# A change to a kernel

A Trainium2 kernel in raw Bass. Each change is traced through the code before it is run; then its result is given, and at the end why.

## The inputs

From the reference program:

~~~python
D_MODEL = 1024
BATCH = 1
SEQ = 512
DEPTH = 2
GRID_W = 64
CTX_LEN = 256
HEAD_DIM = 64
N_HEADS_TOTAL = D_MODEL // HEAD_DIM
A_HEADS = N_HEADS_TOTAL // 2
A_KV_HEADS = A_HEADS // 4
A_REP = A_HEADS // A_KV_HEADS
B_HEADS = N_HEADS_TOTAL // 4
C_HEADS = N_HEADS_TOTAL // 4
DIFF_DIM = HEAD_DIM // 2
WIN_H_MAX = 8
WIN_W = 16
Q_BLOCK = 128
FFN_DIM = ((8 * D_MODEL // 3 + 127) // 128) * 128
ROPE_THETA = 10000.0
EPS = 1e-6
IN_SIZES = (A_HEADS * HEAD_DIM, A_KV_HEADS * HEAD_DIM, A_KV_HEADS * HEAD_DIM,
            B_HEADS * HEAD_DIM, B_HEADS * HEAD_DIM, B_HEADS * HEAD_DIM,
            C_HEADS * HEAD_DIM, C_HEADS * HEAD_DIM, C_HEADS * HEAD_DIM)
IN_COLS = A_HEADS * HEAD_DIM + 2 * A_KV_HEADS * HEAD_DIM + 3 * B_HEADS * HEAD_DIM + 3 * C_HEADS * HEAD_DIM
CHUNK = 64
QBLOCK = 128
MIX_WIDTH = D_MODEL
CONV_WIDTH = MIX_WIDTH // 4
CONV_K = 3
ATT_WIDTH = (MIX_WIDTH - CONV_WIDTH) // 2
DSA_HEADS = ATT_WIDTH // HEAD_DIM
ROPE_DIM = HEAD_DIM // 4
def setup_inputs(seed=0):
    out = dict(first_inputs(seed))
    for name, value in second_inputs(seed + 1).items():
        if name != "x":
            out[name + "_2"] = value
    return out
def setup_inputs(seed=0):
    import zlib
    import numpy as np
    out = dict(_drawn_inputs(seed))
    spreads = {}
    factors = {'b_ada': 3.048,
     'g_norm1': 8.0,
     'gq_a': 8.0,
     'gk_a': 8.0,
     'gq_b': 8.0,
     'gk_b': 8.0,
     'rpb_b': 8.0,
     'gq_c': 8.0,
     'gk_c': 8.0,
     'lambda_q1': 8.0,
     'lambda_k1': 8.0,
     'lambda_q2': 8.0,
     'lambda_k2': 6.825,
     'g_subln': 21.672,
     'g_norm2': 8.0,
     'conv_b': 8.0,
     'rel_bias_2': 3.241}
    for name, (base, spread) in spreads.items():
        noise = np.random.default_rng([zlib.crc32(name.encode()), seed]).standard_normal(out[name].shape)
        drawn = base * np.exp(spread * noise) if base else spread * noise
        out[name] = __import__('jax').numpy.asarray(drawn.astype(out[name].dtype))
    for name, factor in factors.items():
        out[name] = (out[name] * factor).astype(out[name].dtype)
    return out
~~~

## The kernel

This version passes the check below. Parts that the changes do not touch are left out, as marked.

~~~python
import math
from contextlib import ExitStack
import numpy as np
import concourse.bass as bass
from concourse import mybir
F32 = mybir.dt.float32
F32R = mybir.dt.float32r
I32 = mybir.dt.int32
ALU = mybir.AluOpType
ACT = mybir.ActivationFunctionType
AX = mybir.AxisListType
P = 128
D = 1024
KT = D // P
SEQ = 512
CTX = 256
# ... lines 17 to 21 left out
B_HEADS = 4
# ... lines 23 to 45 left out
def constant_arrays():
    i = np.arange(P)
    eye = (i[:, None] == i[None, :]).astype(np.float32)
    mean = np.full((P, P), 1.0 / D, np.float32)
# ... lines 50 to 71 left out
    pack = np.concatenate([eye, eye[::-1], blk64, blk32, pair, half_d, half_i, causal, window, freq, head, mean[:, :1]], axis=1)
# ... lines 73 to 84 left out
PCOL, NPARAM = param_columns()
NGRP = -(-NPARAM // P)
GAINS = ("gq_a", "gk_a", "gq_b", "gk_b", "gq_c", "gk_c", "g_subln")
def weight_chunks():
# ... lines 89 to 97 left out
    for l in range(DEPTH):
# ... lines 99 to 106 left out
        for s in streams(l):
            for step in ffn_steps(GROUPS_1, 2):
                if step[0] == "up":
                    _, g, j, part = step
# ... lines 111 to 146 left out
TOKENS = {"x": SEQ, "c": CTX}
# ... lines 148 to 181 left out
    before = [m for m in range(j) if m % 2 == j % 2 and ("blk" in tiles[m] or is_value(tiles[m]))]
# ... lines 183 to 208 left out
def build(nc, A, out, counts):
# ... lines 210 to 215 left out
    def mark(name, key, by=1):
        totals[name] = totals.get(name, 0) + by
        assert (name, key) not in marked, (name, key)
        marked.add((name, key))
        counts[name, key] = totals[name]
        return sems[name], by
    def at(name, key):
        if strict:
            return sems[name], counts[name, key]
        return sems[name], counts.get((name, key), 1)
    marked = set()
    strict = bool(counts)
# ... lines 228 to 233 stand in the diff
        HL = sb("h_lo", [P, KT, SEQ], F32R)
        RAW = sb("w_raw", [P, NRAW, KT, P])
        WH = sb("w_hi", [P, NSPLIT, KT, P], F32R)
        WL = sb("w_lo", [P, NSPLIT, KT, P], F32R)
        ACC = sb("acc", [P, SEQ])
        RSTD = sb("rstd", [P, SEQ])
        WORK = sb("work", [P, 4 * 768])
        PACK = sb("const_sb", [P, 8 * P + 64 + 2 + 6 + 1])
        PRM = sb("params", [P, NGRP, P])
# ... lines 243 to 255 left out
        SUBS = sb("sub_stats", [P, 2, 8])
        TOP8 = sb("top8", [P, 8])
# ... lines 258 to 263 stand in the diff
        FREQ = PACK[:, 8 * P + 64:8 * P + 66]
        HEAD_SCALE = PACK[:, 8 * P + 66:8 * P + 72]
        MEAN = PACK[:, 8 * P + 72:8 * P + 73]
        BLK = (BLK64, BLK32)
        SQ = [WORK[:, 512 * i:512 * i + 512] for i in range(2)]
        TMP = [WORK[:, 1024 + 512 * i:1536 + 512 * i] for i in range(2)]
        SQ4 = SQ + TMP
        MEMN = WORK[:, 0:2 * D].rearrange("p (i c) -> p i c", i=2)
# ... lines 272 to 277 stand in the diff
        def prm_range(name, i, n):
            c = PCOL[name][0] + i
# ... lines 280 to 308 stand in the diff
        TBK = sb("rel_bias_t", [P, 6, 256], where=ph)
        DMASK = sb("sel_mask", [P, 4, SEQ], where=ph)
        PT2 = sb("probs_t_2", [P, 2, 8 * P], where=ph)
        FFN_BYTES = 4 * SEQ * (4 * 8 + 2 * 3)
        MIX_BYTES = 4 * ((19 + 4) * SEQ + 4 * 384 + 4 * P + 6 * 256 + 2 * 8 * P)
        sb("gap", [P, (FFN_BYTES - MIX_BYTES) // 4], where=ph)
# ... lines 315 to 320 stand in the diff
        MH = sb("mem_hi", [P, KT, MEM], F32R, where=ph)
        ML = sb("mem_lo", [P, KT, MEM], F32R, where=ph)
# ... lines 323 to 328 stand in the diff
        REL_PAD = nc.dram_tensor("rel_pad", (12, 384), F32).ap()
        for i in range(NRAW):
# ... lines 331 to 339 stand in the diff
                     "group_turned", "pt_copied_act", "pt_copied_dve", "pv_done", "o_step", "o_squared", "sub_sum", "sub_taken", "sub_rstd", "sub_spread",
                     "sub_std", "sub_normed", "o_hi", "o_lo", "resid", "mid_ready", "conv_step", "silu_ready", "prod_ready", "hid_hi",
# ... lines 342 to 345 left out
        ROW_VIEWS = {"b_ada": A["b_ada"].rearrange("l (r p) -> (l r) p", p=P),
# ... lines 347 to 352 left out
        def row_pieces(name):
            c0, n = PCOL[name]
            view = ROW_VIEWS[name] if name in ROW_VIEWS else A[name].rearrange("l (r p) -> (l r) p", p=P)
# ... lines 356 to 362 stand in the diff
            return slot.rearrange("p k c -> p (k c)").rearrange("p (k n) -> p k n", n=4 * P)
        @block.sync
        def _(sp):
            def rest_of_rows():
                for name in PCOL:
                    if name not in FIRST_ROWS + ("gains",):
                        for a, to, view in row_pieces(name):
                            sp.dma_start(to, view).then_inc(*mark("rows_in", (name, a), 16))
                for i, name in enumerate(("lambda_q1", "lambda_k1", "lambda_q2", "lambda_k2")):
                    for l in range(DEPTH):
                        sp.dma_start(LAMV[:, l, i, :], A[name][l:l + 1, :].broadcast_to([P, 32])).then_inc(
                            *mark("lam_in", "last" if (i, l) == (3, DEPTH - 1) else (name, l), 16))
                sp.dma_start(RELC[:, :], bass.AP(A["rel_reversed"].tensor, 0, [[0, P], [REL_SIZE, 12]]),
                             allow_slow_non_contiguous=True).then_inc(*mark("rows_in", "rel_const", 16))
            for i in range(4):
                if i == 3:
                    sp.wait_ge(*at("turned", "first_rows"))
# ... lines 380 to 382 left out
            def table(l, n):
# ... lines 384 to 388 left out
                if n < 4:
                    sp.dma_start(ROPE[:, n, :], A["const_rope"][:, n, :]).then_inc(*mark("rope_in", (l, n), 16))
# ... lines 391 to 393 left out
                part, h = (n - 4) // B_HEADS, (n - 4) % B_HEADS
# ... lines 395 to 401 left out
            for c, (name, layer, k0, nk, pieces) in enumerate(CHUNKS):
                if c - 1 in tables:
                    table(*tables[c - 1])
                if c == rel[6]:
                    sp.wait_ge(*at("zeroed", "rows"))
                    sp.dma_start(RELR[:, 127:127 + REL_SIZE], A["rel_reversed"].rearrange("l h r -> (l h) r")).then_inc(
                        *mark("rel_in", "last", 16))
                if c == rel[20]:
                    sp.wait_ge(*at("zeroed", "rel"))
                    sp.dma_start(REL_PAD[:, :], RELR[:, :]).then_inc(*mark("rel_written", "last", 16))
                if c >= NRAW:
                    sp.wait_ge(*at("w_used" if CHUNKS[c - NRAW][0] == "w_ada" else "w_lo", c - NRAW))
# ... lines 414 to 438 left out
        def lin_bank(i):
            return i % 4
# ... lines 441 to 446 stand in the diff
        def rms_bank(S):
            return 2 if S[0] == "n1" else 6
        def rms_sums(S):
            if S[0] == "n1" and S[2] == 0:
                return PS[:, int(S[1] == "c"), 0:TOKENS[S[1]] // P]
            return PS[:, rms_bank(S), 0:TOKENS[S[1]] // P]
# ... lines 453 to 458 left out
        def attention_plan_1(stream, layer):
            nt = TOKENS[stream] // P
# ... lines 461 to 643 left out
        def _(pool):
# ... lines 645 to 649 left out
            def own(name, key, ins):
                ins.then_inc(*mark(name, key))
                pool.wait_ge(*at(name, key))
# ... lines 653 to 667 left out
            for c, (name, _, _, nk, _) in enumerate(CHUNKS):
# ... lines 669 to 680 left out
                pool.wait_ge(*at("w_hi", c))
# ... lines 682 to 685 left out
                m.then_inc(*mark("w_lo", c))
        @block.tensor
        def _(pe):
# ... lines 689 to 700 left out
            def weights(c):
                w = (WH[:, c % NSPLIT], WL[:, c % NSPLIT])
                pe.wait_ge(*at("w_lo", c))
# ... lines 704 to 709 left out
            def first_tiles(cs, T, normed):
                ws = [weights(c) for c in cs[:2]]
                for k in range(KT):
# ... lines 713 to 718 left out
                    for i, w in enumerate(ws):
                        m = pe.matmul(PS[:, lin_bank(i), 0:T], w[0][:, k, :], HL[:, k, 0:T], start=False, stop=k == KT - 1)
                        if k == KT - 1:
                            m.then_inc(*mark("w_used", cs[i]))
            def turn_in(S, ns):
                for i in ns:
                    for half in range(2):
# ... lines 726 to 729 left out
                        for k in range(4):
                            m = pe.transpose(PS[:, b, k * P:(k + 1) * P], rows[:, i, (4 * half + k) * P:(4 * half + k + 1) * P],
                                             IDENT)
                        m.then_inc(*mark("turned", (S, 2 * i + half)))
            def keep_busy(n, bank):
                for _ in range(n):
                    pe.matmul(PS[:, bank, :], IDENT, PACK[:, 0:4 * P], start=True, stop=True)
            def tok_sum(parts, n, bank, col):
                for _, signal in parts:
                    pe.wait_ge(*signal)
                for t in range(n):
                    for i, (sums, _) in enumerate(parts):
# ... lines 742 to 751 stand in the diff
                parts = [(ACC, at("sum_step", (S, KT - 2))), (SQ4[(KT - 1) % 4], at("sq_ready", (S, KT - 1)))]
                if whole_sum(S):
                    parts = [(ACC, at("sum_step", (S, "total")))]
                bank = rms_bank(S)
                if S[0] == "n1" and S[2] == 0:
                    bank = int(S[1] == "c")
                    pe.wait_ge(*at("turned_taken", ("in", 11)))
# ... lines 759 to 765 stand in the diff
                pe.wait_ge(*at("resid", (S, 0 if ln[0] != "ln3" else KT * (len(GROUPS_2) - 1))))
                pe.matmul(PS[:, ln_bank(ln) + 2, :], MEAN.broadcast_to([P, P]), XT[:, 0, :], start=True, stop=True).then_inc(*mark("shift_done", ln))
# ... lines 768 to 771 left out
            def turn_values(S, j, T):
                for t in range(T // P):
                    m = pe.transpose(PS[:, 4 + j % 2, t * P:(t + 1) * P], SQ[j % 2][:, t * P:(t + 1) * P], IDENT)
                m.then_inc(*mark("v_turned", (S, j)))
            def ada_product(bank, w, nk, done, j, last):
                for k in range(nk):
                    g = 32 * (k + done) % P
                    m = pe.matmul(PS[g:g + 2, bank, :], SILU[:, j + k, :], w(k), start=j + k < 4, stop=j + k >= last - 4)
                return m
            def ada(S, i, before):
                for l, b, j in ada_beside(S, i):
                    c, = IDS["ada", l, b, j]
                    pe.wait_ge(*at(f"w_loaded{c % NRAW}", c))
                    if j == 0 and before:
                        pe.wait_ge(*at("ada_rows", before[-1]))
                    w = wide(RAW[:, c % NRAW])
                    ada_product(7, lambda k: w[:, k, :], 2, 2 * j, 2 * j, KT).then_inc(*mark("w_used", c))
# ... lines 789 to 870 left out
            def attend(att, before=(), before_turn=(), before_value=(), beside=None):
                S, steps, turns, groups, PTt = att["S"], att["steps"], att["turns"], att["groups"], att["PT"]
                depth = 1 if att["wide"] or beside is not None else 2
                ada_rows = []
# ... lines 875 to 879 left out
                for i in range(len(steps) + 4):
                    if i < len(steps):
# ... lines 882 to 884 left out
                        for lo in range(0, st["nk"], 512):
                            hi = min(lo + 512, st["nk"])
# ... lines 887 to 907 left out
                    turned = turns[att["after"][i - 1]] if i - 1 in att["after"] else None
                    def turn(fills):
                        for b, a, chunks, _ in fills:
                            bank_free(b)
                            for n, (lane, kt) in enumerate(chunks):
                                j, part = turned["parts"][lane]
# ... lines 914 to 969 left out
                    for block in ada_last(S, i - 1):
                        b = att["ada_bank"][block]
                        pe.wait_ge(*at("ada_rows", block))
                        bank_free(b)
                        ada_turn(AROW, lambda n: PS[:, turn_bank(b), 2 * n:2 * n + 2]).then_inc(*mark("ada_turned", block))
# ... lines 975 to 1011 left out
                            before_last()
            def layer_norm(S, mem_tiles=None):
# ... lines 1014 to 1033 stand in the diff
                    keep_busy(3, b)
            def first_turn(b):
                pe.wait_ge(*at("ada_rows", (0, b)))
                ada_turn(FIRST_ROW, lambda n: PS[:, 4, 8 * b + 2 * n:8 * b + 2 * n + 2]).then_inc(*mark("first_turned", b))
# ... lines 1038 to 1045 stand in the diff
            def first_block(b):
                pe.wait_ge(*at(f"ada_in{b}", "first"))
                ada_product(4 + b, lambda k: WA[:, b, k, :], KT, 0, 0, KT).then_inc(*mark("first_used", b))
            first_block(0)
            pe.wait_ge(*at("x_in", 3))
            turn_in("in", range(4))
            pe.wait_ge(*at("ctx_in", 5))
# ... lines 1053 to 1060 left out
            first_turn(2)
            first_turn(3)
            def late_params():
# ... lines 1064 to 1073 stand in the diff
                    project(("qkv", s, l), qkv_tiles(s, l), IDS["qkv", s, l], TOKENS[s], {0: PAIR, 2: PAIR}, ("n1", s, l))
                for s in streams(l):
                    att = attention_plan_1(s, l)
# ... lines 1077 to 1087 left out
                    else:
                        out_proj(("out", s, l), IDS["out", s, l], TOKENS[s], att, other=("out", "x", l) if s == "c" else None)
                    if s == streams(l)[-1]:
                        rms_stat(("n2", s, l), 2)
                def turn_mem():
                    pe.wait_ge(*at("mem_in", "last"))
# ... lines 1094 to 1100 left out
            for l in range(DEPTH):
# ... lines 1102 to 1132 left out
                def mem_tiles(ns):
# ... lines 1134 to 1157 left out
            for i in (0, 2, 4, 6, 1, 3, 5, 7):
                for k in range(4):
                    if i < 2:
                        pe.wait_ge(*at("x_ready", (("ln3", DEPTH - 1), 4 * i + k)))
                    m = pe.transpose(PS[:, OUT_BANK[i], k * P:(k + 1) * P], XT[:, 4 * (i % 2) + k, i // 2 * P:(i // 2 + 1) * P],
                                     IDENT)
                m.then_inc(*mark("out_turned", i))
        @block.scalar
        def _(act):
            def split(c):
                nk = CHUNKS[c][3]
                act.wait_ge(*at(f"w_loaded{c % NRAW}", c))
                if c >= NSPLIT:
                    act.wait_ge(*at("w_used", c - NSPLIT))
                nc.scalar.activation(WH[:, c % NSPLIT, 0:nk, :], RAW[:, c % NRAW, 0:nk, :], ACT.Copy).then_inc(
                    *mark("w_hi", c))
            def gain_rows():
                for l in range(DEPTH):
# ... lines 1176 to 1182 stand in the diff
            def split_ahead(c):
                if c + AHEAD < len(CHUNKS) and CHUNKS[c + AHEAD][0] != "w_ada" and c not in split_early:
                    split(c + AHEAD)
# ... lines 1186 to 1193 left out
            def square(S, tile, k, ready):
                act.wait_ge(*ready)
                if k >= 4:
                    act.wait_ge(*at("sum_step", (S, max(k - 4, 1))))
                nc.scalar.activation(SQ4[k % 4][:, 0:tile.shape[1]], tile, ACT.Square).then_inc(*mark("sq_ready", (S, k)))
            def rms_std(S):
                act.wait_ge(*at("stat_done", S))
                nc.scalar.activation(tok(S), rms_sums(S), ACT.Sqrt, bias=EPSC[:, 0:1]).then_inc(
# ... lines 1202 to 1208 left out
            def project(S, tiles, cs, T, dst, off, beside=lambda i, half: None):
                n = len(tiles)
                for i in range(n + 1):
                    beside(i - 1, 0)
                    if i < n:
# ... lines 1214 to 1217 left out
                        act.wait_ge(*at("w_used", cs[i]))
# ... lines 1219 to 1225 left out
                        to = SQ[i % 2][:, 0:T] if is_value(t) else dst[:, t["slot"], off:off + T]
                        nc.scalar.activation(to, ps, ACT.Copy, scale=t.get("scale", 1.0)).then_inc(
# ... lines 1228 to 1236 left out
            def beside_residual(S, down, n, T, x, rms=None, ln=None, first=None):
                def one(k):
# ... lines 1239 to 1242 left out
                    if first is not None:
                        act.wait_ge(*at("resid", (S, down + k)))
                        nc.scalar.activation(HH[:, k, :], x[:, k, :], ACT.Copy).then_inc(*mark("h_hi", (first, k)))
# ... lines 1246 to 1269 left out
            def attend(att, beside=None):
# ... lines 1271 to 1282 left out
                ada_rows = []
# ... lines 1284 to 1350 left out
            def ffn(S, cs, T, l, groups, parts, x, rms=None, ln=None, first=None):
# ... lines 1352 to 1370 left out
                for n, step in enumerate(steps):
# ... lines 1372 to 1378 left out
                    q, part = up // parts, up % parts
                    act.wait_ge(*at("w_used", cs[n]))
# ... lines 1381 to 1405 left out
            def layer_norm(S, cs=None, evict=None, first=None):
# ... lines 1407 to 1411 left out
                act.wait_ge(*at("tok_var", S))
                nc.scalar.activation(LN_STD, LN_VAR, ACT.Sqrt, bias=EPSC[:, 1:2]).then_inc(*mark("tok_std", S))
# ... lines 1414 to 1416 left out
                for k in range(KT):
# ... lines 1418 to 1422 left out
                    if S != ("ln3", DEPTH - 1):
                        nc.scalar.activation(HH[:, k, :], XT[:, k, :], ACT.Identity, bias=b, scale=g).then_inc(
                            *mark("h_hi", (S, k)))
                    nc.scalar.activation(XT[:, k, :], XT[:, k, :], ACT.Identity, bias=b, scale=g).then_inc(
                        *mark("x_ready", (S, k)))
            act.dma_start(PACK[:, :], A["const_pack"]).then_inc(*mark("consts_in", "pack", 16))
            act.wait_ge(*at("zeroed", "prows"))
            pieces = [piece for name in FIRST_ROWS for piece in row_pieces(name)]
            for n, (a, to, view) in enumerate(pieces):
                act.dma_start(to, view).then_inc(*mark("first_rows_in", "last" if n == len(pieces) - 1 else a, 16))
            for i in range(6):
                src = A["x"][0, i * P:(i + 1) * P, :] if i < 4 else A["ctx"][0, (i - 4) * P:(i - 3) * P, :]
                act.dma_start(XN[:, i, :], src).then_inc(*mark("x_in" if i < 4 else "ctx_in", i, 16))
            act.wait_ge(*at("zeroed", "rpb"))
            act.dma_start(RPBR[:, 48:79], A["rpb_b"].rearrange("l h a b -> (l h a) b")).then_inc(*mark("bias_in", "rpb", 16))
            act.wait_ge(*at("turned_taken", "first_rows"))
            c0 = PCOL["c"][0] % P
# ... lines 1440 to 1445 stand in the diff
                if b:
                    act.wait_ge(*at("first_turned", b - 1))
                nc.scalar.activation(FIRST_ROW, PS[:, 4 + b, :], ACT.Copy).then_inc(*mark("ada_rows", (0, b)))
            def first_squares(s):
                S, x = ("n1", s, 0), XT if s == "x" else CT
                for k in range(KT):
                    if s == "c" and k < 4:
                        m = KT - 4 + k
                        act.wait_ge(*at("sum_step", (("n1", "x", 0), m if m < KT - 1 else "total")))
                    square(S, x[:, k, 0:TOKENS[s]], k, at("turned_taken", ("in", 7 if s == "x" else 11)))
# ... lines 1456 to 1465 left out
            for l in range(DEPTH):
                for s in ("c", "x"):
# ... lines 1468 to 1470 left out
                    if (s, l) == ("c", 0):
                        act.wait_ge(*at("bias_in", "rpb"))
                        act.dma_start(RPB_PAD, RPBR[:, :].unsqueeze(1).broadcast_to([120, 64, P])).then_inc(
# ... lines 1474 to 1485 left out
                for s in streams(l):
                    norm(("n2", s, l), TOKENS[s], lambda k: MOD[:, l, 24 + k, int(s == "c"):int(s == "c") + 1],
                         IDS["ffn", s, l][0])
                    if l == DEPTH - 1:
# ... lines 1490 to 1493 left out
                        act.dma_start(POSI, A["positions_2"][0:1, :].broadcast_to([P, SEQ])).then_inc(
# ... lines 1495 to 1497 left out
            for l in range(DEPTH):
# ... lines 1499 to 1514 left out
                nc.scalar.activation(MH[:, :, :], CT[:, :, :], ACT.Copy).then_inc(*mark("mem_hi_made", l))
                out_proj(("mix_out", l), IDS["mix_out", l], SEQ, XT, ln=("ln1", l))
                def evict(n):
                    act.wait_ge(*at("w_used", IDS[kv][n]))
                    if n >= KT + 2:
                        act.wait_ge(*at("v_turned", (kv, n - 2)))
                    nc.scalar.activation(MK[:, n, :] if n < KT else SQ[n % 2][:, 0:MEM], PS[:, lin_bank(n), 0:MEM],
                                         ACT.Copy).then_inc(*mark("raw_copied", (kv, n)))
# ... lines 1523 to 1527 left out
                for n in range(KT):
                    split_ahead(IDS["mem_q", l][n])
                    act.wait_ge(*at("w_used", IDS["mem_q", l][n]))
                    nc.scalar.activation(MQ[:, n, :], PS[:, lin_bank(n), :], ACT.Copy, scale=1.0 / 16).then_inc(
# ... lines 1532 to 1537 left out
            for i in (0, 2, 4, 6, 1, 3, 5, 7):
                act.wait_ge(*at("out_turned", i))
                nc.scalar.activation(OUTS[:, i // 2, 512 * (i % 2):512 * (i % 2) + 512], PS[:, OUT_BANK[i], :], ACT.Copy).then_inc(
# ... lines 1541 to 1547 left out
        def _(dve):
            def own(name, key, ins):
                ins.then_inc(*mark(name, key))
                dve.wait_ge(*at(name, key))
            def lo(name, key, out_ap, full, hi):
                nc.vector.tensor_tensor(out_ap, full, hi.bitcast(F32), ALU.subtract).then_inc(*mark(name, key))
            def add_square(S, k, T, total):
                if k == 0 or k == KT - 1 and not (len(S) == 3 and whole_sum(S)):
                    return
                for m in ((0, 1) if k == 1 else (k,)):
# ... lines 1558 to 1566 stand in the diff
                        dve.wait_ge(*at("turned", (S, 2 * i + half)))
                        d, t = dst(i)
                        nc.vector.tensor_copy(d[:, 4 * half:4 * half + 4, t * P:(t + 1) * P],
                                              PS[:, (2 * i + half) % 4, :].rearrange("p (k c) -> p k c", c=P)).then_inc(
                                                  *mark("turned_taken", (S, 2 * i + half)))
            def norm(S, src, T, gain, bias):
                dve.wait_ge(*at("rstd_spread", S))
                for k in range(KT + 1):
                    if k < KT:
                        if k >= 2:
                            dve.wait_ge(*at("h_lo", (S, k - 2)))
                        nc.vector.scalar_tensor_tensor(TMP[k % 2][:, 0:T], src[:, k, 0:T], gain(k), PS[:, 7, 0:T],
                                                       ALU.mult, ALU.mult).then_inc(*mark("norm_mid", (S, k)))
                    if k:
                        j = k - 1
                        dve.wait_ge(*at("h_hi", (S, j)))
                        nc.vector.scalar_tensor_tensor(HL[:, j, 0:T], TMP[j % 2][:, 0:T], bias(j),
                                                       HH[:, j, 0:T].bitcast(F32), ALU.add, ALU.subtract).then_inc(
                                                           *mark("h_lo", (S, j)))
            def project(S, tiles, cs, T, dst, off, tables, v_dst, beside=lambda i, half: None):
                n = len(tiles)
                rotated = []
                for i in range(n + 2):
                    beside(i - 1, 0)
                    j = i - 1
                    if 0 <= j < n and "blk" in tiles[j]:
# ... lines 1593 to 1598 left out
                        nc.vector.scalar_tensor_tensor(q, q, HG[:, S[2], t["gain"]:t["gain"] + 1], r, ALU.mult,
                                                       ALU.mult).then_inc(*mark("qk_step", (S, j, "norm")))
                    j = i - 2
                    if 0 <= j < n and tiles[j]["kind"] == "qk" and tiles[j]["rope"] is not None:
# ... lines 1603 to 1612 left out
                        nc.vector.tensor_tensor(r, PS[:, 6 + j % 2, 0:T], tables[:, t["rope"] + 1, 0:T], ALU.mult).then_inc(
# ... lines 1614 to 1622 left out
            def residual(S, n, c, ps, k, T, x, gate, scale, prev=None):
                dve.wait_ge(*at("w_used", c))
# ... lines 1625 to 1647 left out
                    own("shifted", (ln, m), nc.vector.scalar_tensor_tensor(
                        x[:, m, :], PS[:, ln_bank(ln) + 2, :], -float(KT), x[:, m, :], ALU.mult, ALU.add))
                add_square((ln, "var"), k - 1, T, RSTD)
                if k < KT - 1:
                    own("sum_step", ((ln, "mean"), k), nc.vector.tensor_tensor(
                        ACC[:, :], x[:, 0, :] if k == 1 else ACC[:, :], x[:, k, :], ALU.add))
# ... lines 1654 to 1781 left out
            def angle(i):
# ... lines 1783 to 1785 left out
                shift = 0.0 if i % 2 else math.pi / 2
# ... lines 1787 to 1798 left out
            def ffn(S, cs, T, l, groups, parts, x, gate, rms=None, ln=None, first=None, before_last=None):
                total = sum(n for _, n in groups)
                place = [(g, j) for g, (_, n) in enumerate(groups) for j in range(n)]
                def product(q):
                    if parts == 2:
                        dve.wait_ge(*at("silu_ready", (S, q)))
                        nc.vector.tensor_tensor(mid(MG, q, T), mid(MG, q, T), mid(MU, q, T),
                                                ALU.mult).then_inc(*mark("prod_ready", (S, q)))
                    else:
# ... lines 1808 to 1810 left out
                        nc.vector.tensor_tensor(mid(MG, q, T), mid(MU, q, T), mid(MU, q, T),
                                                ALU.mult).then_inc(*mark("prod_ready", (S, q)))
# ... lines 1813 to 1817 left out
                for n, step in enumerate(ffn_steps(groups, parts)):
# ... lines 1819 to 1830 left out
                    if S == ("ffn", "x", 0) and up == 2:
                        nc.vector.memset(RELR[:, :], 0.0).then_inc(*mark("zeroed", "rows"))
# ... lines 1833 to 1836 left out
                    q, part = up // parts, up % parts
                    if parts == 2:
# ... lines 1839 to 1844 left out
                        nc.vector.scalar_tensor_tensor(
                            m[:, 0:T - 1], ps[:, 1:T], prm("conv_w", i + 4 * FT), m[:, 0:T - 1],
                            ALU.mult, ALU.add).then_inc(*mark("conv_step", (S, up, "after")))
                        if part == 1:
# ... lines 1849 to 1860 left out
                        if q == total - 1:
                            hidden_lo(q)
# ... lines 1863 to 1875 stand in the diff
                        lo("h_lo", (S, k), HL[:, k, :], XT[:, k, :], HH[:, k, :])
                dve.wait_ge(*at("rstd_spread", S))
                for k in range(KT):
                    own("norm_step", (S, k), nc.vector.tensor_tensor(XT[:, k, :], XT[:, k, :], PS[:, b + 2, :], ALU.mult))
                    if k == 0:
                        dve.wait_ge(*at("mean_spread", S))
                    nc.vector.tensor_tensor(XT[:, k, :], XT[:, k, :], PS[:, b + 3, :], ALU.subtract).then_inc(
                        *mark("norm_mid", (S, k)))
                    if k >= 2:
# ... lines 1885 to 1891 stand in the diff
            nc.vector.memset(EPSC[:, 1:2], LN_EPS).then_inc(*mark("zeroed", "ln_eps"))
            dve.wait_ge(*at("turned", "first_rows"))
            c0 = PCOL["c"][0] % P
            nc.vector.tensor_copy(PRM[:, 0, :], PS[:, 3, 0:P]).then_inc(*mark("param_step", "first_rows"))
            nc.vector.tensor_copy(PRM[:, PCOL["c"][0] // P, c0:c0 + 16], PS[:, 3, P + c0:P + c0 + 16]).then_inc(
                *mark("turned_taken", "first_rows"))
            dve.wait_ge(*at("consts_in", "pack"))
            own("param_step", "sel", nc.vector.tensor_tensor(SEL[:, :], IDENT[:, 0:2], IDENT[:, 32:34], ALU.add))
            for g in (64, 96):
                own("param_step", ("sel", g), nc.vector.tensor_tensor(SEL[:, :], SEL[:, :], IDENT[:, g:g + 2], ALU.add))
            def late_params():
                dve.wait_ge(*at("turned", "params"))
                own("param_step", "prm", nc.vector.tensor_copy(PRM[:, 1:NGRP, :], PS[:, 6, 0:(NGRP - 1) * P].rearrange(
                    "p (g c) -> p g c", c=P)))
                src = prm_range("gains", 0, 2 * len(GAINS)).rearrange("p (l i) -> p l i", i=len(GAINS))[:, :, 0:6]
                own("param_step", "hg", nc.vector.tensor_tensor(
                    HG[:, :, 0:6], src, HEAD_SCALE.unsqueeze(1).broadcast_to([P, 2, 6]), ALU.mult))
            def lam_sums():
                prod = WORK[:, 2048 + 2 * P:2048 + 3 * P].rearrange("p (l a d) -> p l a d", l=2, a=2)
                dve.wait_ge(*at("lam_in", "last"))
# ... lines 1912 to 1917 left out
            def lam_ends():
                dve.wait_ge(*at("param_act", "lam_exp"))
                for l in range(DEPTH):
# ... lines 1921 to 1925 left out
                    nc.vector.tensor_scalar(HG[:, l, 6:7], prm("gains", l * len(GAINS) + 6), 1.0 - lam_init, None,
                                            ALU.mult).then_inc(*mark("param_step", ("g_sub", l)))
# ... lines 1928 to 1931 left out
            def gain_mod(l, a, b):
                for w, name in enumerate(("g_norm1", "g_norm2")):
                    if not a <= 8 + 24 * w < b:
                        continue
                    for s in range(2):
                        nc.vector.scalar_tensor_tensor(GMOD[:, l, w, s, :], MOD[:, l, 8 + 24 * w:16 + 24 * w, s], 1.0,
                                                       prm_range(name, l * KT, KT), ALU.add, ALU.mult).then_inc(
                                                           *mark("param_step", ("gmod", l, w, s)))
            turn_in("in", range(6), lambda i: (XT, i) if i < 4 else (CT, i - 4))
            for S in (("n1", "x", 0), ("n1", "c", 0)):
                for k in range(KT):
                    if S[1] == "c" and k == 1:
                        dve.wait_ge(*at("stat_done", ("n1", "x", 0)))
# ... lines 1945 to 2070 left out
~~~

## The check

Each version is built for the chip and then run in the instruction-level simulator with its race detector on. The run must end, and the outputs must be finite and agree with the reference within bounds. A version can fail by a data race, a semaphore race, a deadlock, NaN or inf, wrong values, a read of memory that it has not written, or a refusal by the build. The simulator fills memory that was never written with NaN and refuses most reads of bytes that still belong to an earlier tile. The race detector takes semaphore waits and drains, with what follows from them, as order. Queue order serves between TensorE's matmuls and transposes, except in the row-tile case below; on another engine it does not order a compute instruction's write after an earlier compute instruction's read, whatever the distance. It also counts as data races, when nothing orders them, two engines on one PSUM bank and 32-partition quadrant, reads included; two matmuls from different row tiles of one tiling mode into one bank and quadrant; and two Pool instructions in which different Q7 cores both read or both write the same 16 partitions, the cores being counted from each operand's start partition. A wait on an engine's compute instruction covers its earlier compute instructions. Most reads of SBUF or PSUM bytes last written under another tensor's name are refused, padding included.

## Change 1, to the kernel above

~~~diff
--- before.py
+++ after.py
@@ -228,6 +228,7 @@
     with ctx:
         def sb(name, shape, dt=F32, where=ctx):
             return where.enter_context(nc.sbuf_tensor(name, shape, dt))
+        sb("align", [P, 96])
         XT = sb("x_t", [P, KT, SEQ])
         CT = sb("ctx_t", [P, KT, CTX])
         HH = sb("h_hi", [P, KT, SEQ], F32R)
@@ -258,6 +259,8 @@
         IW = sb("idx_weights", [P, 4, 8])
         TOK = sb("tok_stats", [P, 11, 4])
         WARM = sb("table_warm", [P, 16])
+        IDR = sb("ident_r", [P, P], F32R)
+        RC = sb("spread_parts", [P, 2, 8], F32R)
         PS = ctx.enter_context(nc.psum_tensor("psum", [P, 8, 512], F32))
         IDENT, FLIP, BLK64, BLK32, PAIR, HALF_D, HALF_I, CAUSAL = (PACK[:, i * P:(i + 1) * P] for i in range(8))
         WINDOW = PACK[:, 8 * P:8 * P + 64]
@@ -272,6 +275,8 @@
         POSI = WORK[:, 2560:3072].bitcast(I32)
         PROBS = {width: [WORK[:, width * i:width * (i + 1)] for i in range(4 * 768 // width)] for width in (512, 768)}
         FIRST_ROW = WORK[:, 2048 + 3 * P:2048 + 7 * P]
+        def param_rows(g):
+            return RSTD[:, g * P:(g + 1) * P] if g < 4 else PROWS[:, :]
         def prm(name, i):
             c = PCOL[name][0] + i
             return PRM[:, c // P, c % P:c % P + 1]
@@ -280,29 +285,33 @@
             return PRM[:, :, :].rearrange("p g c -> p (g c)")[:, c:c + n]
         ph = ExitStack()
         XN = sb("x_nat", [P, 6, D], where=ph)
-        PROWS = sb("param_rows", [P, NGRP, P], where=ph)
+        PROWS = sb("param_rows", [P, P], where=ph)
         RPBR, RELR = WORK[0:120, 2048 + 7 * P:2048 + 8 * P], RSTD[0:12, P:SEQ]
         WA = sb("w_ada_first", [P, 4, KT, 4 * P], where=ph)
         LAMV = WORK[:, 2048:2048 + 2 * P].rearrange("p (l a d) -> p l a d", l=2, a=4)
         ph.close()
         ph = ExitStack()
+        sb("align_1", [P, 8], where=ph)
         QK = sb("qk_t", [P, 13, SEQ + CTX], where=ph)
         VN = sb("v_nat", [P, 6, 640], where=ph)
         TB = sb("win_bias", [P, B_HEADS, 14, GRID_W], where=ph)
         ROPE = sb("rope_1", [P, 4, SEQ], where=ph)
         PT = sb("probs_t", [P, 2, 12 * P], where=ph)
-        AROW = sb("ada_rows", [P, 4 * P], where=ph)
+        AROW = ROPE[:, 0, :]
         ph.close()
         ph = ExitStack()
+        sb("align_c", [P, 8], where=ph)
         OC = sb("out_c", [P, KT, SEQ + CTX], F32R, where=ph)
         ph.close()
         ph = ExitStack()
+        sb("align_f", [P, 8], where=ph)
         GH = sb("hid_hi", [P, 2, 8, SEQ], F32R, where=ph)
         GL = sb("hid_lo", [P, 2, 8, SEQ], F32R, where=ph)
         MU = sb("mid_u", [P, 3, SEQ], where=ph)
         MG = sb("mid_g", [P, 3, SEQ], where=ph)
         ph.close()
         ph = ExitStack()
+        sb("align_2", [P, 8], where=ph)
         QK2 = sb("qk_t_2", [P, 19, SEQ], where=ph)
         VN2 = sb("v_nat_2", [P, 4, 384], where=ph)
         DV = sb("dv_nat", [P, 4, P], where=ph)
@@ -315,6 +324,7 @@
         ROPE2 = sb("rope_2", [P, 4, SEQ], where=ph)
         ph.close()
         ph = ExitStack()
+        sb("align_m", [P, 8], where=ph)
         MQ = sb("mem_q_t", [P, KT, SEQ], where=ph)
         MK = sb("mem_k_t", [P, KT, MEM], where=ph)
         MV = sb("mem_v", [P, 2, D], where=ph)
@@ -323,6 +333,7 @@
         PT3 = sb("probs_t_3", [P, 2, 4 * P], where=ph)
         ph.close()
         ph = ExitStack()
+        sb("align_o", [P, 8], where=ph)
         OUTS = sb("out_nat", [P, 4, D], where=ph)
         ph.close()
         RPB_PAD = nc.dram_tensor("rpb_pad", (120, 64, P), F32).ap()
@@ -331,9 +342,9 @@
             sem(f"w_loaded{i}")
         for i in range(4):
             sem(f"ada_in{i}")
-        for name in ("w_hi", "w_lo", "w_used", "consts_in", "lam_in", "rows_in", "first_rows_in", "gains_in", "x_in", "ctx_in", "mem_in",
+        for name in ("w_hi", "w_lo", "w_used", "consts_in", "ident_made", "lam_in", "rows_in", "first_rows_in", "gains_in", "x_in", "ctx_in", "mem_in",
                      "bias_in", "rel_in", "rope_in", "tab_in", "bias2_in", "pad_written", "rel_written", "rel_flipped", "zeroed", "x_ready", "first_turned", "first_used", "ada_rows", "ada_turned", "ada_taken", "v_turned", "mem_hi_made", "mem_lo_made", "turned", "turned_taken", "param_step", "param_act",
-                     "ada_done", "sq_ready", "sum_step", "stat_done", "tok_step", "tok_var", "tok_std", "tok_rstd", "tok_mean", "rstd_spread", "mean_spread",
+                     "ada_done", "sq_ready", "sum_step", "mean_done", "stat_done", "tok_step", "tok_var", "tok_std", "tok_rstd", "tok_mean", "rstd_spread", "mean_spread",
                      "shift_done", "shifted", "norm_step", "norm_mid", "h_hi", "h_lo", "h_lo_pool",
                      "lin_done", "raw_copied", "raw_squared", "v_copied", "blk_done", "blk_std", "qk_step",
                      "rot_done", "rope_step", "scores_done", "bias_step", "neg_max", "exp_done", "mix_step", "sum_recip", "recip_turned", "recip_copied",
@@ -356,7 +367,7 @@
             a = c0
             while a < c0 + n:
                 b = min(c0 + n, (a // P + 1) * P)
-                yield a, PROWS[a % P:a % P + b - a, a // P, :], view[a - c0:b - c0, :]
+                yield a, param_rows(a // P)[a % P:a % P + b - a, :], view[a - c0:b - c0, :]
                 a = b
         ROPE_LAG, BIAS_LAG = (8, 2), 8
         def wide(slot):
@@ -441,6 +452,8 @@
         RMS = [(kind, s, l) for l in range(DEPTH) for kind in ("n1", "n2") for s in streams(l if kind == "n2" else 0)]
         def tok(S):
             return TOK[:, RMS.index(S), 0:TOKENS[S[1]] // P]
+        def spread_columns(S):
+            return (0 if S[1] == "x" else 4), TOKENS[S[1]] // P
         LN_MEAN, LN_VAR, LN_STD, LN_SHIFT = (TOK[:, len(RMS) + i, :] for i in range(4))
         def whole_sum(S):
             return (S[0], S[2]) == ("n1", 0) or S == ("n2", "x", 0)
@@ -742,10 +755,11 @@
                         m = pe.matmul(PS[:, bank, col + t:col + t + 1], sums[:, t * P:(t + 1) * P], MEAN, start=i == 0,
                                       stop=i == len(parts) - 1)
                 return m
-            def tok_rows(bank, column):
-                for t in range(column.shape[1]):
-                    m = pe.matmul(PS[:, bank, t * P:(t + 1) * P], column[:, t:t + 1].broadcast_to([P, P]), IDENT, start=True,
-                                  stop=True)
+            def tok_rows(bank, c0, n):
+                for t in range(n):
+                    for part in range(2):
+                        m = pe.matmul(PS[:, bank, t * P:(t + 1) * P], RC[:, part, c0 + t:c0 + t + 1].broadcast_to([P, P]),
+                                      IDR[:, :], start=part == 0, stop=part == 1)
                 return m
             def rms_stat(S, busy=0):
                 keep_busy(busy, 3 if S[0] == "n1" else 7)
@@ -759,7 +773,7 @@
                 tok_sum(parts, TOKENS[S[1]] // P, bank, 0).then_inc(*mark("stat_done", S))
             def spread(S):
                 pe.wait_ge(*at("tok_rstd", S))
-                tok_rows(7, tok(S)).then_inc(*mark("rstd_spread", S))
+                tok_rows(7, *spread_columns(S)).then_inc(*mark("rstd_spread", S))
                 if S != ("n1", "c", 0):
                     keep_busy(2, 6 if S[0] == "n1" else 3)
             def ln_shift(ln, S):
@@ -1014,20 +1028,20 @@
                 b = ln_bank(S)
                 if mem_tiles is not None:
                     mem_tiles([0])
-                else:
-                    keep_busy(3, b)
-                tok_sum([(ACC, at("sum_step", ((S, "mean"), KT - 2))), (XT[:, KT - 1, :], at("shifted", (S, KT - 1)))],
-                        4, b + 3, 0)
+                tok_sum([(ACC, at("sum_step", ((S, "mean"), KT - 2)))], 4, b + 3, 0)
+                if mem_tiles is None:
+                    keep_busy(1, b)
+                tok_sum([(XT[:, KT - 1, :], at("shifted", (S, KT - 1)))], 4, b + 3, 4).then_inc(*mark("mean_done", S))
                 tok_sum([(RSTD, at("sum_step", ((S, "var"), KT - 2))),
-                         (SQ4[(KT - 1) % 4], at("sq_ready", ((S, "var"), KT - 1)))], 4, b + 3, 4).then_inc(*mark("stat_done", S))
+                         (SQ4[(KT - 1) % 4], at("sq_ready", ((S, "var"), KT - 1)))], 4, b + 3, 8).then_inc(*mark("stat_done", S))
                 if mem_tiles is not None:
                     mem_tiles([1])
                 else:
                     keep_busy(1, b)
                 pe.wait_ge(*at("tok_rstd", S))
-                tok_rows(b + 2, LN_STD).then_inc(*mark("rstd_spread", S))
+                tok_rows(b + 2, 0, 4).then_inc(*mark("rstd_spread", S))
                 pe.wait_ge(*at("tok_mean", S))
-                tok_rows(b + 3, LN_SHIFT).then_inc(*mark("mean_spread", S))
+                tok_rows(b + 3, 4, 4).then_inc(*mark("mean_spread", S))
                 if mem_tiles is not None:
                     mem_tiles([2, 3])
                 elif S != ("ln3", DEPTH - 1):
@@ -1038,8 +1052,8 @@
             pe.wait_ge(*at("consts_in", "pack"))
             pe.wait_ge(*at("first_rows_in", "last"))
             pe.wait_ge(*at("zeroed", "prows"))
-            pe.transpose(PS[:, 3, 0:P], PROWS[:, 0, :], IDENT)
-            pe.transpose(PS[:, 3, P:2 * P], PROWS[:, PCOL["c"][0] // P, :], IDENT).then_inc(*mark("turned", "first_rows"))
+            pe.transpose(PS[:, 3, 0:P], param_rows(0), IDENT)
+            pe.transpose(PS[:, 3, P:2 * P], param_rows(PCOL["c"][0] // P), IDENT).then_inc(*mark("turned", "first_rows"))
             pe.wait_ge(*at("turned_taken", "first_rows"))
             pe.wait_ge(*at("param_act", "silu"))
             pe.wait_ge(*at("zeroed", "banks"))
@@ -1064,10 +1078,12 @@
                 pe.wait_ge(*at("rows_in", "rel_const"))
                 pe.wait_ge(*at("gains_in", "last"))
                 for g in range(1, NGRP):
-                    m = pe.transpose(PS[:, 6, (g - 1) * P:g * P], PROWS[:, g, :], IDENT)
+                    m = pe.transpose(PS[:, 6, (g - 1) * P:g * P], param_rows(g), IDENT)
                 m.then_inc(*mark("turned", "params"))
             for l in range(DEPTH):
                 for s in ("c", "x"):
+                    if (s, l) == ("c", 0):
+                        pe.wait_ge(*at("ident_made", "r"))
                     spread(("n1", s, l))
                     if (s, l) == ("c", 0):
                         late_params()
@@ -1176,7 +1192,7 @@
                     for i, name in enumerate(GAINS):
                         c = PCOL["gains"][0] + l * len(GAINS) + i
                         w = A[name].shape[1]
-                        to = PROWS[c % P:c % P + 1, c // P, :].rearrange("p (r w) -> p r w", w=w)
+                        to = param_rows(c // P)[c % P:c % P + 1, :].rearrange("p (r w) -> p r w", w=w)
                         act.dma_start(to, A[name][l:l + 1, :].unsqueeze(1).broadcast_to([1, P // w, w])).then_inc(
                             *mark("gains_in", "last" if (l, i) == (DEPTH - 1, len(GAINS) - 1) else (name, l), 16))
             split_early = set()
@@ -1440,6 +1456,8 @@
             silu_in = PRM[:, PCOL["c"][0] // P, c0:c0 + 16].rearrange("p (s k) -> p k s", s=2)
             nc.scalar.activation(SILU[:, :, :], silu_in, ACT.Silu).then_inc(*mark("param_act", "silu"))
             gain_rows()
+            act.wait_ge(*at("consts_in", "pack"))
+            nc.scalar.activation(IDR[:, :], IDENT, ACT.Copy).then_inc(*mark("ident_made", "r"))
             warm_sqrt()
             def first_row(b):
                 act.wait_ge(*at("first_used", b))
@@ -1558,9 +1576,13 @@
                     dve.wait_ge(*at("sq_ready", (S, m)))
                 own("sum_step", (S, "total" if k == KT - 1 else k), nc.vector.tensor_tensor(
                     total[:, 0:T], SQ4[0][:, 0:T] if k == 1 else total[:, 0:T], SQ4[k % 4][:, 0:T], ALU.add))
+            def column_parts(name, S, column, c0, n):
+                own("tok_step", (S, "hi", c0), nc.vector.tensor_copy(RC[:, 0, c0:c0 + n], column))
+                lo(name, S, RC[:, 1, c0:c0 + n], column, RC[:, 0, c0:c0 + n])
             def rms_rstd(S):
                 dve.wait_ge(*at("tok_std", S))
-                nc.vector.reciprocal(tok(S), tok(S)).then_inc(*mark("tok_rstd", S))
+                own("tok_step", (S, "recip"), nc.vector.reciprocal(tok(S), tok(S)))
+                column_parts("tok_rstd", S, tok(S), *spread_columns(S))
             def turn_in(S, ns, dst):
                 for i in ns:
                     for half in range(2):
@@ -1863,13 +1885,17 @@
                     up += 1
             def layer_norm(S):
                 b = ln_bank(S)
+                dve.wait_ge(*at("mean_done", S))
+                own("tok_step", (S, "part"), nc.vector.tensor_copy(LN_MEAN, PS[:, b + 3, 0:4]))
+                own("tok_step", (S, "mean"), nc.vector.tensor_tensor(LN_MEAN, PS[:, b + 3, 4:8], LN_MEAN, ALU.add))
+                own("tok_step", (S, "square"), nc.vector.tensor_tensor(LN_VAR, LN_MEAN, LN_MEAN, ALU.mult))
                 dve.wait_ge(*at("stat_done", S))
-                own("tok_step", (S, "mean"), nc.vector.tensor_copy(LN_MEAN, PS[:, b + 3, 0:4]))
-                own("tok_step", (S, "square"), nc.vector.tensor_tensor(LN_VAR, LN_MEAN, LN_MEAN, ALU.mult))
-                nc.vector.tensor_tensor(LN_VAR, PS[:, b + 3, 4:8], LN_VAR, ALU.subtract).then_inc(*mark("tok_var", S))
+                nc.vector.tensor_tensor(LN_VAR, PS[:, b + 3, 8:12], LN_VAR, ALU.subtract).then_inc(*mark("tok_var", S))
                 dve.wait_ge(*at("tok_std", S))
-                own("tok_rstd", S, nc.vector.reciprocal(LN_STD, LN_STD))
-                nc.vector.tensor_tensor(LN_SHIFT, LN_MEAN, LN_STD, ALU.mult).then_inc(*mark("tok_mean", S))
+                own("tok_step", (S, "recip"), nc.vector.reciprocal(LN_STD, LN_STD))
+                column_parts("tok_rstd", S, LN_STD, 0, 4)
+                own("tok_step", (S, "shift"), nc.vector.tensor_tensor(LN_SHIFT, LN_MEAN, LN_STD, ALU.mult))
+                column_parts("tok_mean", S, LN_SHIFT, 4, 4)
                 def low(k):
                     if S != ("ln3", DEPTH - 1) and not lo_on_pool(S, k):
                         dve.wait_ge(*at("x_ready", (S, k)))
@@ -1885,7 +1911,7 @@
                         low(k - 2)
                 low(KT - 2)
                 low(KT - 1)
-            nc.vector.memset(PROWS[:, NGRP - 1, :], 0.0).then_inc(*mark("zeroed", "prows"))
+            nc.vector.memset(param_rows(NGRP - 1), 0.0).then_inc(*mark("zeroed", "prows"))
             nc.vector.memset(RPBR[:, :], 0.0).then_inc(*mark("zeroed", "rpb"))
             nc.vector.memset(PS[:, 4:8, :], 0.0).then_inc(*mark("zeroed", "banks"))
             nc.vector.memset(EPSC[:, 0:1], EPS).then_inc(*mark("zeroed", "eps"))
~~~

### Trace

1. The hunks, in diff order.
 - `align` [P,96] goes ahead of `XT`; `IDR` [P,128] and `RC` [P,2,8], both F32R, are added.
 - `param_rows(g)` puts groups 0 to 3 in `RSTD` and the rest in `PROWS`, now [P,128]. The row DMAs, gain DMAs, memset and transposes follow it.
 - Alignment pads go ahead of the phases; `AROW` becomes `ROPE[:, 0, :]`.
 - Semaphores `ident_made` and `mean_done` are added.
 - `spread_columns` gives columns 0 to 3 for x, and 4 and 5 for c.
 - `tok_rows` becomes two F32R matmuls per token tile, from `RC` and `IDR`.
 - PE `layer_norm` splits the mean sum into columns 0:4 and 4:8 of bank b+3, with `mean_done`; variance moves to columns 8:12, with `stat_done`.
 - ACT makes `IDR`; PE waits for it before the first spread.
 - DVE gains `column_parts`, and its `layer_norm` starts at `mean_done`.

2. Space. `XN` 6144, `PROWS` 128 and `WA` 16384 words give 22656, where with NGRP = 5 they gave 23168. The first attention phase was 9984+3840+3584+2048+3072+512 = 23040 words and is now 22528+8. Persistent growth is 96+128+16 = 240 words. These two phases shrink by more than that. The other phases grow only by an 8-word pad plus 240 words, and their full totals depend on omitted lines.

3. Does anything overwrite parameter rows in `RSTD` before `late_params` reads them? The late transposes write `PS[:, 6, 0:(NGRP-1)*P]`, so NGRP is at most 5 for one bank, and groups 1 to 3 lie in `RSTD[:, 128:512]`. Both first norms use the whole-sum path into `ACC`. `RELR` overlaps `RSTD[0:12, 128:512]`, but its printed memset is at `S == ("ffn", "x", 0)`, `up == 2`. DVE has by then passed `dve.wait_ge(*at("turned", "params"))` in `late_params`. The PE reads therefore precede that memset. The name stays `rstd`. Closed for the printed writers.

4. The partial last group: `nc.vector.memset(param_rows(NGRP - 1), 0.0)` marks `prows`. ACT waits for this before its row DMAs, and PE waits for it before its first transposes. SP waits for `turned` before issuing the remaining rows. The memset, DMA writers and transposes all name the same selected tensor, so no write goes to a stale `PROWS` group.

5. Does `AROW` meet live rope data? The row shape is [P,512] as before. On PE both streams' projections precede the attention loop, and attention needs the rotated keys. The ada turn waits `ada_rows`. The next rope DMA's waits are omitted, as are the ACT row copies in attention. The printed lines show no collision, and nothing further can be settled there.

6. Operands of the new spread. `IDR` is written by ACT Copy from `IDENT` after `consts_in`; PE waits `ident_made` before `spread(("n1", "c", 0))`. For c, `RC[:, 0, 4:6]` is a copy of the column, and `lo` writes column minus high part to `RC[:, 1, 4:6]`. `own` waits for the high copy before that subtraction. The reciprocal also has its own wait.
 For t = 0, part 0 has start=True and part 1 has start=False; t = 1 is similar. Each result is (high + low) through identity. A later first matmul clears the bank's bits but not its data, as the Trainium skill's PSUM page says, and the earlier tile's pair is complete. Values survive.

7. Reuse of `RC`. n1 c uses columns 4 and 5, x uses 0 to 3. DVE's norm waits `rstd_spread` before consuming the bank, so the next norm's writes follow PE's reads. In layer norm, scale takes 0:4 and shift takes 4:8. While PE reads 0:4, DVE may write 4:8; these are different bytes. Subsequent normalisation waits for `rstd_spread`, then `mean_spread`. No reuse race is found.

8. Now the layer-norm bank, with b = `ln_bank(S)`. PE order is:
 - sum `ACC` for t = 0..3 into b+3 columns 0..3;
 - `keep_busy(1, b)` when there is no memory work;
 - sum `XT[:, 7, :]` into columns 4..7 and increment `mean_done`;
 - sum `RSTD` and `SQ4[3]` into b+3 columns 8..11 and increment `stat_done`.
 Each column has its own start and stop, so clearing bits between them does not lose finished values.

9. DVE order is `wait mean_done`, copy from `PS[:, b + 3, 0:4]`, add from `PS[:, b + 3, 4:8]`, square in SBUF, then `wait stat_done`. The two PSUM reads now precede the `stat_done` wait, whereas the old first read followed it. Each instruction has only one PSUM input, so the operands are legal.

10. Is the PE variance write ordered against those reads? Its waits are `sum_step` at ((S,"var"), 6) and `sq_ready` at ((S,"var"), 7). In `add_square`, k = 7 returns early for this two-element S, so step 6 is the last variance addition. DVE issues it in the residual, before `layer_norm`, so it says nothing about the later copy or add.

11. Could `sq_ready` 7 carry the order? ACT's `square` for k = 7 waits its ready signal and `sum_step` at max(7-4,1) = 3. Step 3 is also a residual step, and the ready signal concerns the shifted tile. The PSUM copy signals `tok_step` (S,"part") and the add signals `tok_step` (S,"mean"). Neither key is waited on by PE or ACT in the printed code; `own` makes DVE alone wait.

12. First trip t = 0 writes column 8, a middle trip t = 2 writes column 10, and the last t = 3 writes column 11. All are in b+3, over 128 partitions. DVE reads columns 0:4 and 4:8 of that bank, over the same four quadrants. After `mean_done`, DVE reading and PE writing have no path between them in either direction. The Trainium skill's PSUM page makes disjoint columns no protection: TensorE writing and VectorE reading one bank and quadrant collide. `stat_done` covers only the later variance read.

13. The remaining layer-norm spreads wait `tok_rstd` and `tok_mean`, both after the DVE reads of b+3, so those overwrites are ordered. The unordered pair is the variance sum against the mean reads.

14. Weighing: the rope-row alias rests partly on omitted lines, while parameter rows and F32R pieces trace through. The bank conflict is in printed code and lacks an ordering edge on every schedule, from the first layer norm on. The forecast is a data race reported there.

Verdict before the run: it fails with a data race (chance of passing: 6 in 100).

### Result

The version failed with a data race.

~~~text
PsumBankConflict: PSUM bank conflict (core 0): DVE READ(psum) and the earlier PE WRITE(psum) both use PSUM bank 7, partitions 0-31, and nothing orders them: the earlier instruction is PE instruction #10857 and engine DVE is only synchronized with PE instructions through #10849.
Prior Instruction I-16767 :  PE Matmult out=[dt.float32@psum_set+3595:[[4096, 128], [1, 1]]] in=[dt.float32@const_sb_set+1096:[[1097, 128], [1, 1]], dt.float32@work_set+1920:[[3072, 128], [1, 128]]] start_tensor_calc=False stop_tensor_calc=True tile_size=(128, 128) tile_position=(0, 0)  update:S[stat_done]++1
Current Instruction I-33969 : DVE TensorCopy wait:S[mean_done]>=1 out=[dt.float32@tok_stats_set+28:[[44, 128], [1, 4]]] in=[dt.float32@psum_set+3584:[[4096, 128], [1, 4]]]  update:S[tok_step]++1
~~~

## Trying a fix

Step 12 found this: PE #10857 writes offset 3595, bank 7 column 11, while DVE's copy reads from 3584, covered only through #10849, the `mean_done` matmul. PE must wait for `tok_step` (S, "mean") before the variance sums; that wait also covers the earlier copy.

~~~diff
--- before.py
+++ after.py
@@ -1033,4 +1033,5 @@
                     keep_busy(1, b)
                 tok_sum([(XT[:, KT - 1, :], at("shifted", (S, KT - 1)))], 4, b + 3, 4).then_inc(*mark("mean_done", S))
+                pe.wait_ge(*at("tok_step", (S, "mean")))
                 tok_sum([(RSTD, at("sum_step", ((S, "var"), KT - 2))),
                          (SQ4[(KT - 1) % 4], at("sq_ready", ((S, "var"), KT - 1)))], 4, b + 3, 8).then_inc(*mark("stat_done", S))
~~~

The add's completion now precedes every variance matmul, and DVE's own wait puts the copy before the add, so both reads are ordered. No cycle arises: DVE reaches the add after `mean_done`, which PE signals first, and needs `stat_done` only later. `tok_step` rises in DVE order, each step awaited. The remaining risk is the earlier `ACC` sum, which no longer waits for `shifted` 7, in layer norms whose bank choice is left out. Chance of passing: 82 in 100.

The patched version passed the check.

The run confirms that the wait orders both mean reads before the variance sums, and that nothing else in the check fails; nothing was run on a chip. It is a cure, with no order beyond the need. It gives up the overlap of the variance sums with the mean reads; the split means and DVE's early start stay. The `ACC` risk named with the patch did not show in the simulator; the lines that choose that bank stay left out.

## Why change 1 failed

The deciding rule comes from the Trainium skill's PSUM page: a TensorE write and a VectorE read of one bank and quadrant at the same time collide even at disjoint columns. In the kernel before change 1 one `stat_done` followed both sums, and DVE waited on it before reading anything. On a chip the overlap, if it happens, raises `PSUM_COLLISION` and can corrupt the read; not run.

The trace in hindsight. The forecast was right. Steps 8 to 12 decided it, and they hold. Step 2 assumed NGRP = 5. Step 3's claim about `ACC` in the first norms, step 4's order of the remaining rows and step 5's `AROW` alias rest partly on left-out lines; the patched version, which adds one PE wait, passed the simulator with them, which says nothing further about a chip. The trace named no second fault, and the runs showed none.

To carry over. When one completion signal over several PSUM sums is split so that a reader starts earlier, check whether the later sums write the bank and quadrant being read with nothing to order them against the reads, since disjoint columns there give no protection.
